# A change to a kernel

A Trainium2 kernel in raw Bass. Each change is traced through the code before it is run; then its result is given, and at the end why.

## The inputs

From the reference program:

~~~python
D_MODEL = 1024
BATCH = 1
SEQ = 1024
DEPTH = 1
N_ATTN_HEADS = 8
HEAD_DIM = 64
ATTN_WIDTH = N_ATTN_HEADS * HEAD_DIM
CONV_GROUPS = 8
CONV_WIDTH = 512
CONV_K = 3
D_FF = 4 * D_MODEL
PLE_DIM = 256
Q_BLOCK = 128
EPS = 1e-6
SPLIT_SIZES = (ATTN_WIDTH, ATTN_WIDTH, ATTN_WIDTH, CONV_WIDTH, CONV_WIDTH, CONV_WIDTH, D_MODEL, D_MODEL)
SPLIT_POINTS = tuple(int(v) for v in np.cumsum(SPLIT_SIZES)[:-1])
D_IN = sum(SPLIT_SIZES)
DEPTH_2 = 2
N_MEM = 256
BLOCK_Q = 128
MIX_WIDTH = D_MODEL
MEM_WIDTH = D_MODEL // 4
MAIN_WIDTH = MIX_WIDTH - MEM_WIDTH
MEM_HEADS = 4
MEM_DIM = MEM_WIDTH // MEM_HEADS
MLA_V = 64
MLA_HEADS = MAIN_WIDTH // MLA_V
MLA_NOPE = 64
MLA_ROPE = 32
MLA_QK = MLA_NOPE + MLA_ROPE
Q_LORA = 384
KV_LORA = 256
ROPE_THETA = 10000.0
MAX_POS_OFFSET = 4096
FOX_DIM = 64
FOX_HEADS = MAIN_WIDTH // FOX_DIM
N_A = (DEPTH_2 + 1) // 2
N_B = DEPTH_2 // 2
A_IN = Q_LORA + KV_LORA + MLA_ROPE + MEM_WIDTH + MIX_WIDTH
_drawn_inputs = setup_inputs
def setup_inputs(seed=0):
    out = dict(first_inputs(seed))
    for name, value in second_inputs(seed + 1).items():
        if name != "x":
            out[name + "_2"] = value
    return out
def setup_inputs(seed=0):
    import zlib
    import numpy as np
    out = dict(_drawn_inputs(seed))
    spreads = {}
    factors = {'g_ple': 8.0,
     'norm_pre_2': 5.145,
     'norm_post_2': 7.744,
     'mem_norm_2': 8.0,
     'q_norm_a_2': 8.0,
     'kv_norm_a_2': 8.0}
    for name, (base, spread) in spreads.items():
        noise = np.random.default_rng([zlib.crc32(name.encode()), seed]).standard_normal(out[name].shape)
        drawn = base * np.exp(spread * noise) if base else spread * noise
        out[name] = __import__('jax').numpy.asarray(drawn.astype(out[name].dtype))
    for name, factor in factors.items():
        out[name] = (out[name] * factor).astype(out[name].dtype)
    return out
~~~

## The kernel

This version passes the check below. Parts that the changes do not touch are left out, as marked.

~~~python
from contextlib import ExitStack
import numpy as np
import concourse.bass as bass
from concourse import mybir
F32 = mybir.dt.float32
F32R = mybir.dt.float32r
I32 = mybir.dt.int32
ALU = mybir.AluOpType
ACT = mybir.ActivationFunctionType
AX = mybir.AxisListType
P = 128
S = 1024
D = 1024
KT = D // P
HALF = 512
# ... lines 16 to 21 left out
MLA_HEADS = 12
FOX_PAIRS = 6
# ... lines 24 to 28 left out
UNITS = 27
C_ID, C_ONE, C_TRI, C_REST = 0, 128, 256, 384
C_MASK01, C_CAP, C_NEG = 512, 768, 1024
C_HEAD = 1536
# ... lines 33 to 39 stand in the diff
V_BGA, V_BGC = 85, 93
V_CONV = 101
V_BF = 113
N_VEC = 114
N_SLABS = {"sb": 3 * SB_PAIRS, "conv": 3 * CONV_TILES, "mix": 3 * KT, "wo": KT,
           "mlp": 4 * (FF // FF_CHUNK), "ple": 2 + KT, "mem": 8,
           "a_in": 2 + 3 + 2 + 1, "mla": MLA_HEADS, "a_gate": KT, "a_out": KT,
           "b_in": 3, "fox": 3 * FOX_PAIRS, "b_gate": KT, "b_out": KT}
TOTAL_SLABS = sum(N_SLABS.values())
# ... lines 49 to 55 left out
        before = self.now(what)
# ... lines 57 to 60 left out
def program(nc, wall, vecs, consts, xt, pt, memt, pos, spill_x, spill_o, spill_out, spill_gate, out):
    ctx = ExitStack()
    def sb(name, shape, dt):
        return ctx.enter_context(nc.sbuf_tensor(name, shape, dt))
    def sem(name):
        return ctx.enter_context(nc.semaphore(name))
    con = sb("con", [P, N_CONST], F32)
    vec = sb("vec", [P, N_VEC], F32)
    tri_r = sb("tri_r", [P, P], F32R)
    rest_r = sb("rest_r", [P, P], F32R)
# ... lines 71 to 77 stand in the diff
    wl = sb("wl", [P, 2, KT, P], F32R)
    with nc.sbuf_tensor("xold_t", [P, KT, S], F32) as xold_t, nc.sbuf_tensor("z_t", [P, KT, S], F32) as z_t:
        pass
    with ExitStack() as second:
        qa2_h, qa2_l, ka2_h, ka2_l = (second.enter_context(nc.sbuf_tensor(n, [P, S], F32R))
                                      for n in ("qa2_h", "qa2_l", "ka2_h", "ka2_l"))
        v1_b = second.enter_context(nc.sbuf_tensor("v1_b", [P, 8, P], F32R))
        vl_a, vl_b = (second.enter_context(nc.sbuf_tensor(n, [P, 8, 64], F32R)) for n in ("vl_a", "vl_b"))
        dg = second.enter_context(nc.sbuf_tensor("dg", [P, 2, HALF], F32R))
        inv = [second.enter_context(nc.sbuf_tensor(f"inv{i}", [P, HALF], F32)) for i in range(2)]
# ... lines 88 to 93 left out
    def at(unit, name, shape, dt, extra=0):
        with ExitStack() as s:
            if unit or extra:
                s.enter_context(nc.sbuf_tensor(name + "_below", [P, unit * UNIT // 4 + extra // 4], F32))
# ... lines 98 to 156 left out
    ka_h, ka_l = at(5, "ka_h", [P, S], F32R), at(6, "ka_l", [P, S], F32R)
    kvf = at(7, "kvf", [P, S], F32)
    v1_a = at(15, "v1_a", [P, 8, P], F32R)
    qa, ka = ((qa_h, qa_l), (qa2_h, qa2_l)), ((ka_h, ka_l), (ka2_h, ka2_l))
# ... lines 161 to 164 left out
    trig = at(18, "trig", [P, S], F32)
    qf = at(19, "qf", [P, S], F32)
    ang = [at(22, "ang0", [P, S], F32), at(19, "ang1", [P, S], F32), at(18, "ang2", [P, S], F32)]
    posi = at(15, "posi", [P, S], I32)
    fkb, fkx, fqb, fqx = ([at(u + 4 * i, f"{n}{i}", [P, S], F32R) for i in range(2)]
# ... lines 170 to 174 left out
    fq_base, fdg = at(1, "fq_base", [P, S], F32), at(2, "fdg", [P, 2, HALF], F32R)
    finv = [at(3, f"finv{i}", [P, HALF], F32, 2048 * i) for i in range(2)]
# ... lines 177 to 182 left out
    ps = ctx.enter_context(nc.psum_tensor("ps", [P, 2, S], F32))
    aux = ctx.enter_context(nc.psum_tensor("aux", [P, 2, HALF], F32))
    row = aux[:, :, :].rearrange("p a b -> p (a b)")
    ob = ctx.enter_context(nc.psum_tensor("ob", [P, 2, HALF], F32))
    init_in, p_in, m_in, pos_in, xold_in = map(sem, ("init_in", "p_in", "m_in", "pos_in", "xold_in"))
    x_in = [sem(f"x_in{k}") for k in range(KT)]
    raw_in, out_in = [sem(f"raw_in{i}") for i in range(2)], [sem(f"out_in{i}") for i in range(4)]
    ot_out, spill_done, end_out = map(sem, ("ot_out", "spill_done", "end_out"))
    w_high, w_split, slab_begun, work_done = map(sem, ("w_high", "w_split", "slab_begun", "work_done"))
    work_free = [sem(f"work_free{i}") for i in range(2)]
    act_end, dve_end, act_chain, dve_chain = map(sem, ("act_end", "dve_end", "act_chain", "dve_chain"))
    const_ready, pads_ready, acc_ready = map(sem, ("const_ready", "pads_ready", "acc_ready"))
    high_ready, tile_ready, tile_split = map(sem, ("high_ready", "tile_ready", "tile_split"))
    sq_ready, sq_used, rt_ready, rs_ready = map(sem, ("sq_ready", "sq_used", "rt_ready", "rs_ready"))
    msq_ready, macc_ready, mstat_done = map(sem, ("msq_ready", "macc_ready", "mstat_done"))
    nt_ready, nh_ready, norm_ready = map(sem, ("nt_ready", "nh_ready", "norm_ready"))
    upd_ready, final_ready = map(sem, ("upd_ready", "final_ready"))
    ln_ready, sp_ready, sph_ready, spl_ready = map(sem, ("ln_ready", "sp_ready", "sph_ready", "spl_ready"))
    tri_done, d_ready, pwh_ready, pwl_ready = map(sem, ("tri_done", "d_ready", "pwh_ready", "pwl_ready"))
    av_done, oh_ready, o_ready = map(sem, ("av_done", "oh_ready", "o_ready"))
    abs_ready, ea_ready, pw_ready, rest_done = map(sem, ("abs_ready", "ea_ready", "pw_ready", "rest_done"))
    z_done, z_free, piece_done, piece_free = map(sem, ("z_done", "z_free", "piece_done", "piece_free"))
    op_left, o_in = map(sem, ("op_left", "o_in"))
    nm_ready, pn_ready, pt_done = map(sem, ("nm_ready", "pn_ready", "pt_done"))
    pth_ready, ptl_ready, oa_done, oa_taken = map(sem, ("pth_ready", "ptl_ready", "oa_done", "oa_taken"))
    table_ready, sin_ready, qn_ready, rope_ready = map(sem, ("table_ready", "sin_ready", "qn_ready", "rope_ready"))
# ... lines 209 to 214 stand in the diff
    qh_ready, ql_ready, kvf_ready, kh_ready, kl_ready, vh_ready, vl_ready = \
        map(sem, ("qh_ready", "ql_ready", "kvf_ready", "kh_ready", "kl_ready", "vh_ready", "vl_ready"))
    fpiece_done, fpiece_free = map(sem, ("fpiece_done", "fpiece_free"))
    ms_done, ms_free = map(sem, ("ms_done", "ms_free"))
    fq_ready, fk_ready, fbias_ready, fqx_ready, fkx_ready, fvh_ready, fvl_ready = \
        map(sem, ("fq_ready", "fk_ready", "fbias_ready", "fqx_ready", "fkx_ready", "fvh_ready", "fvl_ready"))
    gate_out, gate_in = [sem(f"gate_out{i}") for i in range(2)], sem("gate_in")
    silu_ready, mem_o_in, g_made = map(sem, ("silu_ready", "mem_o_in", "g_made"))
# ... lines 223 to 228 left out
    SB_UNITS = []
    for pair in range(SB_PAIRS):
# ... lines 231 to 239 left out
        pair, u = divmod(step, NU // SB_PAIRS)
# ... lines 241 to 251 left out
    def a_units(step):
        return [divmod(u, KT) for u in range(A_UNITS * step, A_UNITS * (step + 1))] if step < MEM_STEPS else []
# ... lines 254 to 257 left out
    B_ACT = {1: "shift", 2: "abs", 3: "exp", 4: "ln", 9: "q", 10: "k", 15: "vt", 16: "v"}
    B_DVE_FIRST = {1: "ones", 5: "out q", 7: "ones v", 9: "out k", 10: "bias row low", 11: "key row", 12: "low q", 13: "out v",
                   16: "other key row"}
# ... lines 261 to 267 stand in the diff
    Y_STEPS = {MLA_LAST + i: m for i, m in ((0, 0), (1, 1), (2, 2), (4, 3), (5, 4), (7, 7), (9, 6))}
    G_STEPS = {2 * N_HT * (p + 1) + AV_LAG + 2: p for p in range(MLA_HEADS // 2 - 1)}
# ... lines 270 to 278 stand in the diff
    FOX_PARTS = {a + i: (piece, *ks) for a, piece in ((0, "v"), (9, "q"), (16, "k"))
                 for i, ks in enumerate(((0, 2), (2, 3), (3, 4), (4, 5), (5, 6), (6, 8)))}
    FOX_PARTS[7] = ("vt", 0, 8)
# ... lines 282 to 284 left out
    def fox_step(step, table):
        pair, c = divmod(step + FOX_AHEAD, 2 * N_HT)
        return (table[c], pair + 1) if c in table and pair + 1 < FOX_PAIRS else (None, 0)
# ... lines 288 to 290 left out
        pair, j = divmod(step, 2 * N_HT)
# ... lines 292 to 298 left out
    LO, HI = slice(0, 64), slice(64, P)
    @block.sync
    def _(sp):
        sp.dma_start(con[:], consts).then_inc(init_in, 16)
# ... lines 303 to 319 left out
    def _(pool):
        def split(s, slab_words):
            loaded, begun, high = slab_words
# ... lines 323 to 326 left out
            pool.wait_ge(w_high, high)
# ... lines 328 to 345 left out
    def _(pe):
# ... lines 347 to 359 left out
        def proj(w, sl, ks, rh, rl, n=S, ready=None, read=None):
# ... lines 361 to 374 left out
        def product(ks, rh, rl, n=S, ready=None, sl=None, read=None):
# ... lines 376 to 379 left out
        def two_products(rh, rl, ready, begun=True, between=None, lead=0, order=tuple(range(KT))):
            if not lead:
                slabs, slots = [slab(), slab()], [work()[1], work()[1]]
            else:
                slabs, slots = [slab()], [work()[1]]
# ... lines 385 to 410 left out
        def transposes(src, n, slab_next=False):
# ... lines 412 to 515 left out
        def logits(u):
            pair, chunk, kb, first, n = SB_UNITS[u]
# ... lines 518 to 539 left out
        def av(u):
            pair, chunk, kb, first, n = SB_UNITS[u]
# ... lines 542 to 563 left out
        for step in range(NU + 3):
# ... lines 565 to 597 left out
        norm_row(S, slab_next=True)
# ... lines 599 to 622 left out
        pe.matmul(ob[:, 1, 0:8], zero_r[:, :].bitcast(F32), ones[:, 0:8], start=True, stop=True,
                  skip_group_check=True).then_inc(slab_begun, 1)
# ... lines 625 to 648 left out
        def mem_scores(layer, n, dst):
# ... lines 650 to 652 left out
            for qi in range(2):
                q0 = c * 256 + qi * P
                (qh, ql), (kh, kl) = [q[:, h % 2, q0:q0 + P] for q in pads[h // 2]], (km_h[layer], km_l[layer])
                for j, (l, r) in enumerate(((qh, kh), (qh, kl), (ql, kh))):
                    m = pe.matmul(dst[:, qi * N_MEM:(qi + 1) * N_MEM], l, r[:, h // 2, :], start=(j == 0), stop=(j == 2),
                                  skip_group_check=True)
# ... lines 659 to 735 left out
        tile_sums(2, S, 1, slab_next=True)
# ... lines 737 to 760 left out
        def latent_kv(h):
            pe.wait_ge(qn_ready, h + 1)
            pe.wait_ge(rope_ready, h + 1)
# ... lines 764 to 774 left out
        def softmax(heads, mx, max_operands, max_ready, parts, parts_ready, value_operands, value_ready, dgs):
            T, M, G = t.take("tiles", heads * N_HT), t.take("maxima", 8 * heads), t.take("sums", 2 * heads)
            def maximum(h, i):
                n, keys = 8 * h + i, (i + 1) * P
                if n > 0:
                    pe.wait_ge(mx_free, M + n)
                if i == 0:
                    max_ready(h)
                q, k = max_operands(h)
                for a, b in widths(keys):
                    pe.matmul(ps[:, mx, a:b], q[:, i * P:(i + 1) * P], k[:, a:b], start=True, stop=(b < keys),
                              skip_group_check=True)
                pe.matmul(ps[:, mx, keys - P:keys], id_r[:, :], neg_q, start=False, stop=True,
                          skip_group_check=True).then_inc(mx_done, 1)
            def scores(u):
                h, i = divmod(u, N_HT)
                c, kb, n0 = HEAD_TILES[i]
                if u >= 2:
                    pe.wait_ge(ph_ready, T + u - 1)
# ... lines 794 to 809 stand in the diff
                g, last = 2 * h + c, kb == 4 * c + 3
                if i == 0:
                    value_ready(h)
                if kb == 0 and g >= 2:
                    pe.wait_ge(ot_made, G + g - 1)
                pe.wait_ge(ph_ready, T + u + 1)
                ph, pl = px_h[u % 4][:, n0:HALF], px_l[u % 4][:, n0:HALF]
                v_ones, v_low = value_operands(h, kb)
                pe.matmul(ob[:, g % 2, n0:HALF], v_ones, ph, start=(kb == 0), stop=False, skip_group_check=True)
                pe.matmul(ob[0:64, g % 2, n0:HALF], v_low, ph, start=False, stop=False, skip_group_check=True)
# ... lines 820 to 835 stand in the diff
                for j, (lw, r) in enumerate(((wh, hh), (wh, hl), (wl, hh))):
                    for a in (0, HALF):
                        m = pe.matmul(ps[:, slot, a:a + HALF], lw[:, sl, k, :], r[:, k, a:a + HALF],
# ... lines 839 to 851 left out
        last_gate(sl, slot, range(5))
        latent_kv(0)
        t.fresh = True
# ... lines 855 to 870 stand in the diff
                    latent_kv(h + 1)
                elif i == 6:
# ... lines 873 to 878 stand in the diff
            if a == 0:
                if number > 0:
                    pe.wait_ge(fpiece_free, number)
# ... lines 882 to 901 left out
        heads = 2 * FOX_PAIRS
        def fox_max_ready(h):
            pe.wait_ge(fq_ready, h + 1)
            pe.wait_ge(fk_ready, h + 1)
            pe.wait_ge(fbias_ready, h + 1)
# ... lines 907 to 913 stand in the diff
        for step in range(-FOX_AHEAD, heads * N_HT + AV_LAG):
            if step == AV_LAG:
# ... lines 916 to 930 stand in the diff
    vcol = lambda c, rows=slice(0, P): vec[rows, c:c + 1]
    ccol = lambda c, rows=slice(0, P): con[rows, c:c + 1]
    @block.scalar
    def _(act):
# ... lines 935 to 943 left out
        def chain(ins):
            ins.then_inc(act_chain, 1)
            act.wait_ge(act_chain, t.next(act_chain))
        def copy(out_, in_, scale=1.0):
            return act.activation(out_, in_, ACT.Copy, scale=scale)
        def take_out(dst, func=ACT.Copy, n=S, **kw):
            w, slot = work()
            act.activation(dst, ps[:, slot, 0:n], func, **kw).then_inc(work_free[slot], 1)
            return w
        def square(src, n=S):
# ... lines 954 to 956 left out
            act.activation(sq[i % 2][:, 0:n], src, ACT.Square).then_inc(sq_ready, 1)
        def roots(n, d, bank=0, late=0):
            act.wait_ge(sq_used, t.now(sq_used) - late)
            act.activation(rt[bank][:, 0:n // P], ob[:, bank, 0:n // P], ACT.Sqrt, bias=ccol(C_EPS), scale=1.0 / d).then_inc(rt_ready, 1)
        def norm_stats(src, ktiles, n, d, ready=None):
# ... lines 962 to 966 left out
        def take_out_with_square(dst):
            w, slot = work()
            square(ps[:, slot, :])
            copy(dst, ps[:, slot, :]).then_inc(work_free[slot], 1)
        def norm_tiles(ktiles, n, dst, between=None, tmp=nt):
            for k in range(ktiles):
                act.wait_ge(nt_ready, t.next(nt_ready))
                copy(dst[:, k, :], tmp[k % 2][:, 0:n]).then_inc(nh_ready, 1)
# ... lines 975 to 979 left out
        def q_pair(q):
            w, slot = work()
            copy(q[LO, 0, :], ps[LO, slot, :], SCALE_64)
            copy(q[HI, 1, :], ps[HI, slot, :], SCALE_64).then_inc(high_ready, 1)
# ... lines 984 to 987 left out
        def sb_take(piece, pair, slot, free):
            if piece == "q":
                q = pads[pair % 2][0]
                copy(q[LO, 0, :], ps[LO, slot, :], SCALE_64)
                copy(q[HI, 1, :], ps[HI, slot, :], SCALE_64).then_inc(high_ready, 1)
            elif piece == "k":
                copy(ks[pair % 2][0][:, :], ps[:, slot, :]).then_inc(high_ready, 1)
# ... lines 995 to 1001 left out
        for step in range(NU + 4):
# ... lines 1003 to 1046 left out
            piece, _, tiles, pair, number = sb_piece(step)
# ... lines 1048 to 1200 left out
        def memory_attention(layer, src, ot, extra):
# ... lines 1202 to 1207 left out
            for step in range(MEM_STEPS + 1):
# ... lines 1209 to 1217 left out
                if step > 0:
# ... lines 1219 to 1221 left out
                    if c == 0 and h == 2:
                        act.wait_ge(ot_out, t.now(ot_out))
                    copy(ot[(LO, HI)[h % 2], c * 256:(c + 1) * 256], ob[0:64, o % 2, 0:256]).then_inc(oa_taken, 1)
                    if c == 3 and h % 2 == 1:
                        act.wait_ge(oa_taken, t.now("oa"))
                        act.dma_start(spill_out[MAIN_TILES + h // 2], ot[:, :]).then_inc(ot_out, 16)
# ... lines 1228 to 1249 left out
        def gates_of_b():
            barrier(act, t, act_end)
            act.wait_ge(ot_out, t.now(ot_out))
# ... lines 1253 to 1257 left out
            for m in range(KT):
# ... lines 1259 to 1262 left out
                copy(y_h[:, m, :], gt_late[m % 2][:, :]).then_inc(high_ready, 1)
# ... lines 1264 to 1273 left out
        act.dma_start(posi[HI, :], pos.partition_broadcast(64)).then_inc(pos_in, 16)
# ... lines 1275 to 1280 left out
        act.activation(trig[HI, :], ang[1][HI, :], ACT.Sin).then_inc(sin_ready, 1)
        roots(S, 384, 0, late=1)
        square(ckv_t[:, 1, :])
        act.wait_ge(ot_out, 32)
        act.wait_ge(gate_out[0], 16 * 3)
# ... lines 1286 to 1293 stand in the diff
            act.wait_ge(q_done, h + 1)
            if h > 0:
                act.wait_ge(ql_ready, h)
            copy(qf[LO, :], ps[LO, LATENT, :], SCALE_MLA).then_inc(qn_ready, 1)
# ... lines 1298 to 1304 stand in the diff
                act.wait_ge(kl_ready, h)
            copy(kvf[:, :], ps[:, LATENT, :]).then_inc(kvf_ready, 1)
        def latent_k_high(h):
            act.wait_ge(kvf_ready, h + 1)
            copy(ka[h % 2][0][LO, :], kvf[LO, :]).then_inc(kh_ready, 1)
        def latent_v_high(h):
# ... lines 1311 to 1323 stand in the diff
                h, i = divmod(u, N_HT)
                g = 2 * h + HEAD_TILES[i][0]
                return g, sums[g % 2][(LO, HI)[h % 2], :]
            def exponential(u):
                n0 = HEAD_TILES[u % N_HT][2]
                act.wait_ge(st_done, T + u + 1)
                if u >= 4:
                    act.wait_ge(pl_ready, T + u - 3)
                act.activation(px[u % 4][:, n0:HALF], aux[:, u % 2, n0:HALF], ACT.Exp).then_inc(ex_ready, 1)
            def high_part(u):
                n0 = HEAD_TILES[u % N_HT][2]
                if u >= 4:
                    act.wait_ge(at_done, T + u - 3)
                act.activation(px_h[u % 4][:, n0:HALF], aux[:, u % 2, n0:HALF], ACT.Exp).then_inc(ph_ready, 1)
            def log_sum(u):
                g, dst = of_chunk(u)
                act.wait_ge(at_done, T + u + 1)
                if g >= 2:
                    act.wait_ge(ot_made, G + g - 1)
                act.activation(dst, ob[HI, g % 2, :], ACT.Ln).then_inc(ls_ready, 1)
            def inverse_sum(u):
# ... lines 1345 to 1350 stand in the diff
                    exponential(step)
                if last_of_chunk(done, heads):
# ... lines 1353 to 1361 stand in the diff
                sent = step - AV_LAG - 3
                if last_of_chunk(sent, heads) and sent % (2 * N_HT) == 2 * N_HT - 1:
                    pair = sent // (2 * N_HT)
                    act.wait_ge(ot_made, G + 4 * pair + 4)
                    act.dma_start(spill_out[pair], ot[:, :]).then_inc(ot_out, 16)
                    t.take(ot_out, 16)
# ... lines 1368 to 1372 left out
        latent_kv(0)
        latent_k_high(0)
        latent_v_high(0)
        evacuated(w7)
# ... lines 1377 to 1387 stand in the diff
                copy(ka2_h[HI, :], ka_h[HI, :].bitcast(F32))
            if step >= 0 and h + 1 < MLA_HEADS and i in parts:
                parts[i](h + 1)
# ... lines 1391 to 1401 left out
        last.then_inc(high_ready, 1)
# ... lines 1403 to 1409 left out
        act.preload_act_table_set("natural_log_exp_and_others")
        def fox_out(piece, pair):
            act.wait_ge(fpiece_done, fox_number(piece, pair) + 1)
# ... lines 1413 to 1419 stand in the diff
            act.wait_ge(fpiece_free, fox_number("vt" if what == "v" else what, pair) + 1)
            if what == "v":
                if h >= 2:
                    act.wait_ge(at_done, fox_base + N_HT * (h - 1))
                copy(fv1[h % 2][:, :, 0:64], fvr[pair % 2][:, :, h % 2 * 64:h % 2 * 64 + 64]).then_inc(fvh_ready, 1)
                return
            if h >= 2:
                act.wait_ge(st_done, fox_base + N_HT * (h - 1))
            if what == "q":
                copy(fqb[h % 2][rows, :], fqr[rows, :]).then_inc(fq_ready, 1)
            else:
                copy(fkb[h % 2][rows, :], fkr[rows, :]).then_inc(fk_ready, 1)
# ... lines 1432 to 1451 left out
        for step in range(-FOX_AHEAD, 2 * FOX_PAIRS * N_HT + AV_LAG + 5):
# ... lines 1453 to 1463 left out
    def _(dve):
# ... lines 1465 to 1476 left out
        def chain(ins):
            dve.wait_ge(dve_chain, link(ins))
        def low(dst, src, hi):
            return dve.tensor_tensor(dst, src, hi.bitcast(F32), ALU.subtract)
        def low_out(dst, hi, slot_src, slot):
            dve.wait_ge(high_ready, t.next(high_ready))
# ... lines 1483 to 1487 left out
        def square_adder(ktiles, late=1, last=None):
            first = t.take("sq", ktiles)
            total = acc if ktiles == KT else cq_acc
            def add(k):
                if k == 1:
# ... lines 1493 to 1495 left out
                    dve.tensor_tensor(total[:, :], sq[first % 2][:, :], sq[(first + 1) % 2][:, :], ALU.add).then_inc(sq_used, 2)
                elif 1 < k < ktiles - late:
                    dve.wait_ge(sq_ready, first + k + 1)
                    dve.wait_ge(sq_used, first + k)
                    dve.tensor_tensor(total[:, :], total[:, :], sq[(first + k) % 2][:, :],
                                      ALU.add).then_inc(last if last is not None and k == ktiles - 1 else sq_used, 1)
            return add
        def add_squares(ktiles):
            add = square_adder(ktiles)
            for k in range(1, ktiles - 1):
                add(k)
        def norm_tiles(src, ktiles, n, gain, hi, lo, between=None, tmp=nt):
            base = t.take(norm_ready, ktiles)
            for k in range(ktiles + 1):
# ... lines 1510 to 1514 left out
                if k > 0:
                    dve.wait_ge(nh_ready, t.next(nh_ready))
                    low(lo[:, k - 1, :], tmp[(k - 1) % 2][:, 0:n], hi[:, k - 1, :]).then_inc(norm_ready, 1)
                    if between:
                        between(k - 1)
        def norm(src, ktiles, n, gain, hi, lo, bank=0):
            norm_row(n, bank)
            norm_tiles(src, ktiles, n, gain, hi, lo)
        def update(ysrc, xsrc, dst, gain, ready=upd_ready, low_part=None, squares=None):
# ... lines 1524 to 1527 left out
            def added(k, linked):
                dve.wait_ge(dve_chain, linked)
                dve.tensor_tensor(dst[:, k, :], xsrc[:, k, :], ysrc[:, k, :], ALU.add).then_inc(ready, 1)
# ... lines 1531 to 1543 left out
        def q_pair(q_high, q_low):
            w, slot = work()
            dve.wait_ge(high_ready, t.next(high_ready))
            for h, rows in ((0, LO), (1, HI)):
                i = dve.scalar_tensor_tensor(out=q_low[rows, h, :], in0=ps[rows, slot, :], scalar=SCALE_64,
                                             in1=q_high[rows, h, :].bitcast(F32), op0=ALU.mult, op1=ALU.subtract)
            i.then_inc(work_free[slot], 1)
        dve.wait_ge(init_in, 32)
        for dst, c in ((tri_r, C_TRI), (rest_r, C_REST), (id_r, C_ID)):
# ... lines 1553 to 1559 stand in the diff
        norm(x_t, KT, S, V_PRE, hh, hl)
        def sb_take(piece, pair, slot, free):
            if piece == "v":
                return
            dve.wait_ge(high_ready, t.next(high_ready))
            if piece == "q":
                q_high, q_low = pads[pair % 2]
                for h, rows in ((0, LO), (1, HI)):
                    i = dve.scalar_tensor_tensor(out=q_low[rows, h, :], in0=ps[rows, slot, :], scalar=SCALE_64,
                                                 in1=q_high[rows, h, :].bitcast(F32), op0=ALU.mult, op1=ALU.subtract)
                i.then_inc(free, 1)
            elif piece == "k":
                low(ks[pair % 2][1][:, :], ps[:, slot, :], ks[pair % 2][0][:, :]).then_inc(free, 1)
# ... lines 1573 to 1578 left out
        for step in range(NU + 4):
            a, m, b = step, step - 1, step - 2
            if 0 <= b < NU:
                pair, chunk, kb, first, n = SB_UNITS[b]
# ... lines 1583 to 1591 left out
            if 0 <= m < NU:
                n = SB_UNITS[m][4]
                dve.wait_ge(sph_ready, m + 1)
                low(sp_l[m % 3][:, :, 0:n], eb[m % 3][:, :, 0:n], sp_h[m % 2][:, :, 0:n]).then_inc(spl_ready, 1)
            if a < NU:
                pair, chunk, kb, first, n = SB_UNITS[a]
# ... lines 1598 to 1613 left out
            if 0 <= b < NU:
                n = SB_UNITS[b][4]
                dve.wait_ge(pwh_ready, b + 1)
                low(pw_l[b % 3][:, :, 0:n], zb[b % 3][:, :, 0:n], pw_h[:, :, 0:n]).then_inc(pwl_ready, 1)
# ... lines 1618 to 1624 left out
            piece, _, tiles, pair, number = sb_piece(step)
# ... lines 1626 to 1829 left out
        def gates_of_b():
            barrier(dve, t, dve_end)
            tiles = 2 * KT
            for m in range(KT):
# ... lines 1834 to 1841 left out
                dve.wait_ge(high_ready, t.next(high_ready))
                low(y_l[:, m, :], g, y_h[:, m, :]).then_inc(tile_split, 1)
# ... lines 1844 to 1877 left out
        chain(dve.tensor_scalar(a1, a1, ccol(C_SHIFT, HI), None, ALU.add))
# ... lines 1879 to 1881 left out
        chain(dve.tensor_tensor(ps[HI, slot, :], ps[HI, slot, :], a_row[HI, :], ALU.mult))
        dve.wait_ge(sin_ready, t.next(sin_ready))
        chain(dve.tensor_scalar(trig[96:P, :], trig[96:P, :], ccol(C_SIGN, slice(96, P)), None, ALU.mult))
        rope(slot, qf).then_inc(work_free[slot], 1)
# ... lines 1886 to 1904 stand in the diff
        def latent_v_low(h):
            dve.wait_ge(vh_ready, h + 1)
# ... lines 1907 to 1913 stand in the diff
                dve.wait_ge(mx_done, M + n + 1)
                if n >= 4:
                    dve.wait_ge(dg_ready, M + n - 3)
                dve.tensor_reduce(nm[:, n % 4:n % 4 + 1], ps[:, mx, 0:(i + 1) * P], AX.X, ALU.max, negate=True).then_inc(mx_free, 1)
            def low_part(u):
                n0 = HEAD_TILES[u % N_HT][2]
                dve.wait_ge(ph_ready, T + u + 1)
                if u >= 4:
# ... lines 1922 to 1930 stand in the diff
                u = step - AV_LAG - 1
                if not last_of_chunk(u, heads):
                    return
                h, i = divmod(u, N_HT)
                c = HEAD_TILES[i][0]
                g, rows = 2 * h + c, (LO, HI)[h % 2]
                dve.wait_ge(inv_ready, G + g + 1)
                if g % 4 == 0:
                    ot_free(g // 4)
                dve.tensor_tensor(ot[rows, c * HALF:(c + 1) * HALF], ob[0:64, g % 2, :], sums[g % 2][rows, :],
                                  ALU.mult).then_inc(ot_made, 1)
            return tile, weighted
# ... lines 1943 to 1948 left out
        def gated(m):
            if m < MAIN_TILES:
                dve.wait_ge(ot_made, 4 * m + 4)
# ... lines 1952 to 1958 left out
        def y_low(m):
            dve.wait_ge(high_ready, t.next(high_ready))
            low(y_l[:, m, :], gate_t[:, m, :], y_h[:, m, :]).then_inc(tile_split, 1)
# ... lines 1962 to 1973 stand in the diff
                parts[i](h + 1)
            weighted(step)
            if step in G_STEPS:
# ... lines 1977 to 1984 left out
        dve.wait_ge(high_ready, t.next(high_ready))
# ... lines 1986 to 1996 left out
        def forget(what):
# ... lines 1998 to 2017 left out
            elif what == "key row":
                key_row(fkb[0], HI)
# ... lines 2020 to 2023 left out
            else:
                move, piece = what.split()
                if move == "out":
# ... lines 2027 to 2033 stand in the diff
            if what == "bias":
                if h >= 2:
                    dve.wait_ge(st_done, fox_base + N_HT * (h - 1))
                dve.tensor_scalar(fqb[h % 2][other, :], fq_base[other, :], ccol(C_HEAD + h, other), None,
                                  ALU.mult).then_inc(fbias_ready, 1)
            elif what == "q":
                dve.wait_ge(fq_ready, h + 1)
                dve.tensor_copy(fqx[h % 2][rows, :], fqb[h % 2][rows, :].bitcast(F32))
                low(fqx[h % 2][other, :], fqr[rows, :], fqb[h % 2][rows, :]).then_inc(fqx_ready, 1)
            elif what == "k":
                dve.wait_ge(fk_ready, h + 1)
                dve.tensor_copy(fkx[h % 2][other, :], fkb[h % 2][rows, :].bitcast(F32))
                low(fkx[h % 2][rows, :], fkr[rows, :], fkb[h % 2][rows, :]).then_inc(fkx_ready, 1)
# ... lines 2047 to 2050 left out
        def fox_out(piece, pair, by_row=f_row):
# ... lines 2052 to 2056 left out
            else:
                if piece == "k":
                    dve.wait_ge(fkx_ready, 2 * pair)
                dst = fkr if piece == "k" else fvt
# ... lines 2061 to 2066 left out
        for step in range(-FOX_AHEAD, 2 * FOX_PAIRS * N_HT + AV_LAG + 2):
# ... lines 2068 to 2084 left out
def tiles_of(w):
    k, m = w.shape[0] // P, w.shape[1] // P
    return w.reshape(k, P, m, P).transpose(2, 1, 0, 3)
def padded(w, cols):
    full = np.zeros((w.shape[0], P), np.float32)
    for at, a, b in cols:
        full[:, at:at + b - a] = w[:, a:b]
    return full
def weight_stream(w_in, w_attn_out, w_conv_out, w_o, w_up, w_down, w_ple_gate, w_ple_proj, w_mem_kv,
                  w_out, w_in_a, w_q_up_a, w_kv_up_a, w_in_b):
    slabs = []
    win = tiles_of(w_in)
    for pair in range(SB_PAIRS):
# ... lines 2098 to 2119 left out
    slabs += list(tiles_of(padded(w_in_a, [(64, 640, 672), (96, 656, 672), (112, 640, 656)])))
    gates_late = list(tiles_of(w_in_a[:, 1696:1952]))
    slabs.append(gates_late[0])
    for h in range(MLA_HEADS):
        q = tiles_of(padded(w_q_up_a, [(0, 96 * h, 96 * h + 96), (96, 96 * h + 80, 96 * h + 96), (112, 96 * h + 64, 96 * h + 80)]))[0]
        kv = tiles_of(w_kv_up_a[:, P * h:P * (h + 1)])[0]
        slabs.append(np.concatenate([q, kv, np.zeros((P, 3, P), np.float32)], 1))
        if h == 0:
# ... lines 2128 to 2134 stand in the diff
    slabs += list(tiles_of(w_in_b[:, 2572:3596])) + list(tiles_of(w_out[1]))
    assert len(slabs) == TOTAL_SLABS
    return np.ascontiguousarray(np.stack(slabs))
def vectors(gains, b_gate, w_conv, b_f):
    v = np.zeros((P, N_VEC), np.float32)
    for at, g in gains:
# ... lines 2141 to 2148 stand in the diff
    i = np.arange(P)
    before = i[:, None] < i[None, :]
    c[:, C_ID:C_ID + P] = np.eye(P)
    c[:, C_ONE:C_ONE + P] = 1.0
    c[:, C_TRI:C_TRI + P] = ~before
    c[:, C_REST:C_REST + P] = before
    c[:, C_MASK01 + P:C_MASK01 + 256] = before
    c[:, C_CAP:C_CAP + P] = NEG
    c[:, C_CAP + P:C_CAP + 256] = np.where(before, -NEG, NEG)
# ... lines 2158 to 2166 stand in the diff
    inv = (np.float32(10000.0) ** (-np.arange(half, dtype=np.float32) / half)).astype(np.float32)
    c[64:, C_INV] = np.tile(inv, 4)
    c[64:96, C_OFF], c[64:96, C_SHIFT] = 0.25, np.pi / 2
# ... lines 2170 to 2200 left out
~~~

## The check

Each version is built for the chip and then run in the instruction-level simulator with its race detector on. The run must end, and the outputs must be finite and agree with the reference within bounds. A version can fail by a data race, a semaphore race, a deadlock, NaN or inf, wrong values, a read of memory that it has not written, or a refusal by the build. The simulator fills memory that was never written with NaN and refuses most reads of bytes that still belong to an earlier tile.

## Change 1, to the kernel above

~~~diff
--- before.py
+++ after.py
@@ -33,7 +33,8 @@
 C_INV, C_OFF, C_SIGN, C_SHIFT = 1548, 1549, 1550, 1551
 C_EPS = 1552
 C_QH, C_QL, C_QONE, C_KH, C_KL, C_KONE = 1553, 1554, 1555, 1556, 1557, 1558
-N_CONST = 1560
+C_FIRST = 1560
+N_CONST = 1592
 V_PRE, V_POST, V_MLP, V_POSTMLP, V_PLE = 0, 8, 16, 24, 32
 V_PRE2, V_POST2, V_MEM = 40, 56, 72
 V_QN, V_KVN = 80, 83
@@ -71,7 +72,7 @@
     id_r = sb("id_r", [P, P], F32R)
     neg_r = sb("neg_r", [P, 2, 256], F32R)
     zero_r = sb("zero_r", [P, P], F32R)
-    ones_r = sb("ones_r", [P, P], F32R)
+    first_r = sb("first_r", [P, 32], F32R)
     neg_flat = neg_r[:, :, :].rearrange("p a b -> p (a b)")
     raw = sb("raw", [P, 2, KT, P], F32)
     wh = sb("wh", [P, 2, KT, P], F32R)
@@ -209,6 +210,7 @@
     rope_made = sem("rope_made")
     row_done, ple_ready, gate_tile = map(sem, ("row_done", "ple_ready", "gate_tile"))
     mx_done, mx_free, dg_ready = map(sem, ("mx_done", "mx_free", "dg_ready"))
+    mrow_done, mrow_ready = map(sem, ("mrow_done", "mrow_ready"))
     st_done, ex_ready, ph_ready, pl_ready, at_done = map(sem, ("st_done", "ex_ready", "ph_ready", "pl_ready", "at_done"))
     ls_ready, inv_ready, ot_made = map(sem, ("ls_ready", "inv_ready", "ot_made"))
     q_done, kv_done, vt_done = map(sem, ("q_done", "kv_done", "vt_done"))
@@ -261,7 +263,7 @@
     B_DVE_LAST = {5: "log", 6: "scan", 7: "high", 8: "low", 9: "bias row", 10: "key base", 11: "bias", 13: "low k"}
     HEAD_TILES = [(c, kb, max(kb * P - c * HALF, 0)) for c in range(2) for kb in range(4 * c + 4)]
     N_HT = len(HEAD_TILES)
-    AV_LAG, MLA_LEAD, FOX_LEAD = 2, 5, 5
+    AV_LAG, LEAD = 2, 5
     LATENT, MLA_MAX, FOX_MAX = 0, 1, 0
     MLA_LAST = (MLA_HEADS - 1) * N_HT
     A_ORDER = (0, 1, 2, 3, 4, 7, 6, 5)
@@ -270,9 +272,18 @@
     G_STEPS.update({MLA_LAST - 2: 7, MLA_LAST - 1: 6})
     G_ORDER = (0, 1, 2, 3, 4, 7, 6, 5)
     FETCH_STEP = MLA_LAST - N_HT + 6
-    def maximum_of(step, lead, heads):
-        h, i = divmod(step + lead, N_HT)
-        return (h, i) if i < 8 and h < heads else (None, None)
+    MAX_AHEAD = {-5: (0, 1), -4: (2,), -3: (3,), -2: (4,), -1: (5,), 0: (6,), 1: (7,)}
+    ROW_AHEAD = {-2: 0, 2: 1}
+    def of_head(step, table, heads, nothing):
+        for h in (max(step, 0) // N_HT, step // N_HT + 1):
+            if h < heads and step - h * N_HT in table:
+                return h, table[step - h * N_HT]
+        return None, nothing
+    def maxima_of(step, heads):
+        h, blocks = of_head(step, MAX_AHEAD, heads, ())
+        return [(h, i) for i in blocks]
+    def row_of(step, heads):
+        return of_head(step, ROW_AHEAD, heads, 0)
     def last_of_chunk(u, heads):
         return 0 <= u < heads * N_HT and HEAD_TILES[u % N_HT][1] == 4 * HEAD_TILES[u % N_HT][0] + 3
     FOX_AHEAD = 5
@@ -794,16 +805,21 @@
                 if i == 0:
                     parts_ready(h)
                 if kb == 0:
-                    pe.wait_ge(dg_ready, M + 8 * h + 4 * c + 4)
+                    pe.wait_ge(mrow_ready, G + 2 * h + c + 1)
                 st = aux[:, u % 2, n0:HALF]
                 for j, (k, q) in enumerate(parts(h)):
-                    pe.matmul(st, k[:, kb * P:(kb + 1) * P], q[:, c * HALF + n0:(c + 1) * HALF],
-                              start=(j == 0), stop=False, skip_group_check=True)
-                m = pe.matmul(st, ones_r[:, :], dgs[:, c, n0:HALF], start=False, stop=(kb < 4 * c), skip_group_check=True)
+                    m = pe.matmul(st, k[:, kb * P:(kb + 1) * P], q[:, c * HALF + n0:(c + 1) * HALF],
+                                  start=(j == 0), stop=(kb < 4 * c and j == len(parts(h)) - 1), skip_group_check=True)
                 if kb >= 4 * c:
                     m = pe.matmul(aux[:, u % 2, n0:n0 + P], neg_q, id_r[:, :], start=False, stop=True,
                                   skip_group_check=True)
                 m.then_inc(st_done, 1)
+            def maxima_row(h, c):
+                pe.wait_ge(dg_ready, M + 8 * h + 4 * c + 4)
+                if c == 0 and h > 0:
+                    pe.wait_ge(ot_made, G + 2 * h - 1)
+                dst = ob[0:32, 0, :] if c == 0 else ps[0:32, mx, HALF:S]
+                pe.matmul(dst, first_r[:, :], dgs[:, c, :], start=True, stop=True, skip_group_check=True).then_inc(mrow_done, 1)
             def values(u):
                 h, i = divmod(u, N_HT)
                 c, kb, n0 = HEAD_TILES[i]
@@ -820,16 +836,17 @@
                 pe.wait_ge(pl_ready, T + u + 1)
                 pe.matmul(ob[:, g % 2, n0:HALF], v_ones, pl, start=False, stop=last,
                           skip_group_check=True).then_inc(at_done, 1)
-            return maximum, scores, values
+            return maximum, maxima_row, scores, values
         def latent_max_ready(h):
             pe.wait_ge(qh_ready, h + 1)
             pe.wait_ge(kh_ready, h + 1)
         def latent_parts_ready(h):
             pe.wait_ge(ql_ready, h + 1)
             pe.wait_ge(kl_ready, h + 1)
-        maximum, scores, values = softmax(
-            MLA_HEADS, MLA_MAX, lambda h: (qa[h % 2][0], ka[h % 2][0]), latent_max_ready,
-            lambda h: [(ka[h % 2][a], qa[h % 2][b]) for a, b in ((0, 0), (0, 1), (1, 0))], latent_parts_ready,
+        maximum, maxima_row, scores, values = softmax(
+            MLA_HEADS, MLA_MAX, lambda h: (qa[h % 2][0][0:96, :], ka[h % 2][0][0:96, :]), latent_max_ready,
+            lambda h: [(ka[h % 2][a][0:rows, :], qa[h % 2][b][0:rows, :]) for a, b, rows in ((0, 0, P), (0, 1, 96), (1, 0, 96))],
+            latent_parts_ready,
             lambda h, kb: (v1[h % 2][:, kb, :], vl[h % 2][:, kb, :]), lambda h: pe.wait_ge(vl_ready, h + 1), dg)
         def last_gate(sl, slot, ks):
             for k in ks:
@@ -855,16 +872,13 @@
         last_gate(sl, slot, range(5, KT)).then_inc(work_done, 1)
         latent_vt(0)
         evacuated(w7)
-        for step in range(-MLA_LEAD, 0):
-            maximum(*maximum_of(step, MLA_LEAD, MLA_HEADS))
-        for step in range(MLA_HEADS * N_HT + AV_LAG):
+        for step in range(-LEAD, MLA_HEADS * N_HT + AV_LAG):
             h, i = divmod(step, N_HT)
-            if h < MLA_HEADS:
+            if 0 <= h < MLA_HEADS:
                 scores(step)
-            mh, mi = maximum_of(step, MLA_LEAD, MLA_HEADS)
-            if mh is not None:
-                maximum(mh, mi)
-            if h + 1 < MLA_HEADS:
+            for block_of in maxima_of(step, MLA_HEADS):
+                maximum(*block_of)
+            if 0 <= h and h + 1 < MLA_HEADS:
                 if i < 3:
                     latent_q(h + 1, i)
                 elif i == 4:
@@ -873,6 +887,9 @@
                     latent_vt(h + 1)
             if step >= AV_LAG:
                 values(step - AV_LAG)
+            rh, rc = row_of(step, MLA_HEADS)
+            if rh is not None:
+                maxima_row(rh, rc)
         output(True)
         def fox_part(piece, a, b, pair):
             number = fox_number(piece, pair)
@@ -907,7 +924,7 @@
         def fox_parts_ready(h):
             pe.wait_ge(fqx_ready, h + 1)
             pe.wait_ge(fkx_ready, h + 1)
-        maximum, scores, values = softmax(
+        maximum, maxima_row, scores, values = softmax(
             heads, FOX_MAX, lambda h: (fqb[h % 2], fkb[h % 2]), fox_max_ready,
             lambda h: [(fkb[h % 2], fqb[h % 2]), (fkx[h % 2], fqx[h % 2])], fox_parts_ready,
             lambda h, kb: (fv1[h % 2][:, kb, :], fvl[:, h % 2, kb, :]), lambda h: pe.wait_ge(fvl_ready, h + 1), fdg)
@@ -916,15 +933,16 @@
                 pe.wait_ge(oa_taken, t.now("oa"))
             if 0 <= step < heads * N_HT:
                 scores(step)
-            if step >= -FOX_LEAD:
-                mh, mi = maximum_of(step, FOX_LEAD, heads)
-                if mh is not None:
-                    maximum(mh, mi)
+            for block_of in maxima_of(step, heads):
+                maximum(*block_of)
             part, pair = fox_step(step, FOX_PARTS)
             if part:
                 fox_part(*part, pair)
             if step >= AV_LAG:
                 values(step - AV_LAG)
+            rh, rc = row_of(step, heads)
+            if rh is not None:
+                maxima_row(rh, rc)
         gates()
         output(False)
         assert t.now("slab") == TOTAL_SLABS, (t.now("slab"), TOTAL_SLABS)
@@ -1286,8 +1304,7 @@
         norm_tiles(3, S, cq_h)
         w6, w7 = t.take("work"), t.take("work")
         act.wait_ge(rope_made, 1)
-        copy(ka_h[64:96, :], qf[64:96, :])
-        copy(ka_h[96:P, :], qf[64:96, :]).then_inc(high_ready, 1)
+        copy(ka_h[64:96, :], qf[64:96, :]).then_inc(high_ready, 1)
         roots(S, 256, 1)
         norm_tiles(2, S, ckv_h)
         def latent_q_nope(h):
@@ -1298,7 +1315,7 @@
         def latent_q_high(h):
             act.wait_ge(qn_ready, h + 1)
             act.wait_ge(rope_ready, h + 1)
-            copy(qa[h % 2][0][:, :], qf[:, :]).then_inc(qh_ready, 1)
+            copy(qa[h % 2][0][0:96, :], qf[0:96, :]).then_inc(qh_ready, 1)
         def latent_kv(h):
             act.wait_ge(kv_done, h + 1)
             if h > 0:
@@ -1311,13 +1328,13 @@
             act.wait_ge(vt_done, h + 1)
             copy(v1[h % 2][:, :, 0:64], ps[:, LATENT, :].rearrange("p (k f) -> p k f", k=8)[:, :, 64:P]).then_inc(vh_ready, 1)
         parts = {2: latent_q_nope, 3: latent_q_high, 4: latent_kv, 5: latent_k_high, 6: latent_v_high}
-        def softmax(heads, lead, dgs, sums):
+        def softmax(heads, mx, dgs, sums, row_dst):
             T, M, G = t.take("tiles", heads * N_HT), t.take("maxima", 8 * heads), t.take("sums", 2 * heads)
             def diagonal(h, i):
                 n = 8 * h + i
                 act.wait_ge(mx_free, M + n + 1)
                 if i % 4 == 0 and h > 0:
-                    act.wait_ge(st_done, T + N_HT * h - (8 if i == 0 else 0))
+                    act.wait_ge(mrow_done, G + 2 * h - 1 + i // 4)
                 act.activation(dgs[:, i // 4, i % 4 * P:(i % 4 + 1) * P], ident, ACT.Identity,
                                scale=nm[:, n % 4:n % 4 + 1]).then_inc(dg_ready, 1)
             def of_chunk(u):
@@ -1345,6 +1362,10 @@
                 g, dst = of_chunk(u)
                 act.wait_ge(ls_ready, G + g + 1)
                 act.activation(dst, dst, ACT.Exp, scale=-1.0).then_inc(inv_ready, 1)
+            def maxima_row(h, c):
+                act.wait_ge(mrow_done, G + 2 * h + c + 1)
+                src = ob[0:32, 0, :] if c == 0 else ps[0:32, mx, HALF:S]
+                copy(row_dst(h)[:, c * HALF:(c + 1) * HALF], src).then_inc(mrow_ready, 1)
             def tile(step):
                 done = step - AV_LAG - 1
                 if 0 <= step < heads * N_HT:
@@ -1353,9 +1374,11 @@
                     log_sum(done)
                 if 0 <= step < heads * N_HT:
                     high_part(step)
-                mh, mi = maximum_of(step, lead, heads) if step >= -lead else (None, None)
-                if mh is not None:
-                    diagonal(mh, mi)
+                rh, rc = row_of(step, heads)
+                if rh is not None:
+                    maxima_row(rh, rc)
+                for block_of in maxima_of(step, heads):
+                    diagonal(*block_of)
                 if last_of_chunk(done, heads):
                     inverse_sum(done)
             def send(step):
@@ -1377,11 +1400,11 @@
         gates_from_dram()
         gate_with_silu(7, w7, gate_t[:, 7, :])
         act.preload_act_table_set("natural_log_exp_and_others")
-        tile, _ = softmax(MLA_HEADS, MLA_LEAD, dg, inv)
+        tile, _ = softmax(MLA_HEADS, MLA_MAX, dg, inv, lambda h: qa[h % 2][0][96:P, :])
         def y_high(m):
             act.wait_ge(g_made, G_ORDER.index(m) + 1)
             copy(y_h[:, m, :], gate_t[:, m, :]).then_inc(high_ready, 1)
-        for step in range(-MLA_LEAD, MLA_HEADS * N_HT + AV_LAG + 5):
+        for step in range(-LEAD, MLA_HEADS * N_HT + AV_LAG + 5):
             h, i = divmod(step, N_HT)
             tile(step)
             if step == 0:
@@ -1413,7 +1436,10 @@
             if pair >= 2:
                 act.wait_ge(fvl_ready, 2 * pair - 2)
             copy(fvr[pair % 2][:, :, :], ps[:, FOX_SLOT, :].rearrange("p (k f) -> p k f", k=8)).then_inc(fpiece_free, 1)
-        fox_tile, fox_send = softmax(2 * FOX_PAIRS, FOX_LEAD, fdg, finv)
+        def fox_row(h):
+            a = 64 * (1 - h % 2) + 32 * (1 - h // 6)
+            return fqb[h % 2][a:a + 32, :]
+        fox_tile, fox_send = softmax(2 * FOX_PAIRS, FOX_MAX, fdg, finv, fox_row)
         fox_base = t.now("tiles") - 2 * FOX_PAIRS * N_HT
         def fox_high(what, h):
             pair, rows = h // 2, (LO, HI)[h % 2]
@@ -1553,7 +1579,7 @@
             dve.tensor_copy(dst[:, :], con[:, c:c + P])
         dve.tensor_copy(neg_flat, con[:, C_NEG:C_NEG + 512])
         dve.memset(zero_r[:, :].bitcast(F32), 0.0)
-        dve.memset(ones_r[:, :].bitcast(F32), 1.0).then_inc(const_ready, 1)
+        dve.tensor_copy(first_r[:, :], con[:, C_FIRST:C_FIRST + 32]).then_inc(const_ready, 1)
         add = square_adder(KT, 0, acc_ready)
         for k in range(1, KT):
             add(k)
@@ -1886,19 +1912,20 @@
         evacuated(w)
         dve.tensor_scalar(trig[HI, :], trig[HI, :], SCALE_MLA, None, ALU.mult).then_inc(rope_made, 1)
         norm(cq_t, 3, S, V_QN, cq_h, cq_l)
+        dve.memset(ka_h[96:P, :].bitcast(F32), 1.0)
         gate_scaled(6, gt_late)
         norm(ckv_t, 2, S, V_KVN, ckv_h, ckv_l, 1)
         def rope_low(high, rest):
             dve.wait_ge(high_ready, t.next(high_ready))
-            low(rest[64:96, :], qf[64:96, :], high[64:96, :])
-            return low(rest[96:P, :], qf[64:96, :], high[64:96, :])
+            return low(rest[64:96, :], qf[64:96, :], high[64:96, :])
         chain(rope_low(ka_h, ka_l))
         def latent_rope(h):
             dve.wait_ge(q_done, h + 1)
-            dve.tensor_tensor(qf[HI, :], ps[HI, LATENT, :], trig[HI, :], ALU.mult).then_inc(rope_ready, 1)
+            chain(dve.tensor_tensor(qf[HI, :], ps[HI, LATENT, :], trig[HI, :], ALU.mult))
+            dve.tensor_tensor(qf[64:96, :], qf[64:96, :], qf[96:P, :], ALU.add).then_inc(rope_ready, 1)
         def latent_q_low(h):
             dve.wait_ge(qh_ready, h + 1)
-            low(qa[h % 2][1][:, :], qf[:, :], qa[h % 2][0][:, :]).then_inc(ql_ready, 1)
+            low(qa[h % 2][1][0:96, :], qf[0:96, :], qa[h % 2][0][0:96, :]).then_inc(ql_ready, 1)
         def latent_k_low(h):
             dve.wait_ge(kh_ready, h + 1)
             low(ka[h % 2][1][LO, :], kvf[LO, :], ka[h % 2][0][LO, :]).then_inc(kl_ready, 1)
@@ -1907,7 +1934,7 @@
             low(vl[h % 2][:, :, :], ps[:, LATENT, :].rearrange("p (k f) -> p k f", k=8)[:, :, 64:P],
                 v1[h % 2][:, :, 0:64]).then_inc(vl_ready, 1)
         parts = {2: latent_rope, 4: latent_q_low, 6: latent_k_low, 7: latent_v_low}
-        def softmax(heads, lead, mx, sums, ot_free):
+        def softmax(heads, mx, sums, ot_free):
             T, M, G = t.take("tiles", heads * N_HT), t.take("maxima", 8 * heads), t.take("sums", 2 * heads)
             def maximum(h, i):
                 n = 8 * h + i
@@ -1922,9 +1949,8 @@
                     dve.wait_ge(at_done, T + u - 3)
                 low(px_l[u % 4][:, n0:HALF], px[u % 4][:, n0:HALF], px_h[u % 4][:, n0:HALF]).then_inc(pl_ready, 1)
             def tile(step):
-                mh, mi = maximum_of(step, lead, heads) if step >= -lead else (None, None)
-                if mh is not None:
-                    maximum(mh, mi)
+                for block_of in maxima_of(step, heads):
+                    maximum(*block_of)
                 if 0 <= step < heads * N_HT:
                     low_part(step)
             def weighted(step):
@@ -1962,12 +1988,12 @@
         def ot_read(pair):
             if pair > 0:
                 dve.wait_ge(g_made, pair)
-        tile, weighted = softmax(MLA_HEADS, MLA_LEAD, MLA_MAX, inv, ot_read)
-        for step in range(-MLA_LEAD, MLA_HEADS * N_HT + AV_LAG + 2):
+        tile, weighted = softmax(MLA_HEADS, MLA_MAX, inv, ot_read)
+        for step in range(-LEAD, MLA_HEADS * N_HT + AV_LAG + 2):
             h, i = divmod(step, N_HT)
             tile(step)
             if step == 0:
-                dve.tensor_copy(ka2_l[HI, :], ka_l[HI, :].bitcast(F32))
+                dve.tensor_copy(ka2_l[64:96, :], ka_l[64:96, :].bitcast(F32))
             if step == 1:
                 dve.memset(v1[1][:, :, 64:P].bitcast(F32), 1.0)
             if step >= 0 and h + 1 < MLA_HEADS and i in parts:
@@ -2027,7 +2053,7 @@
                     fox_out(piece, 0, b_row)
                 else:
                     fox_low(piece, 0)
-        fox_tile, fox_weighted = softmax(2 * FOX_PAIRS, FOX_LEAD, FOX_MAX, finv, lambda pair: dve.wait_ge(ot_out, 64 + 16 * pair))
+        fox_tile, fox_weighted = softmax(2 * FOX_PAIRS, FOX_MAX, finv, lambda pair: dve.wait_ge(ot_out, 64 + 16 * pair))
         fox_base = t.now("tiles") - 2 * FOX_PAIRS * N_HT
         def fox_low(what, h):
             pair, rows, other = h // 2, (LO, HI)[h % 2], (HI, LO)[h % 2]
@@ -2128,7 +2154,7 @@
             slabs.append(gates_late[1])
     slabs += list(tiles_of(w_out[0]))
     slabs += list(tiles_of(w_in_b[:, 2316:2572]))
-    slabs += list(tiles_of(padded(w_in_b, [(16 * q, 2304, 2316) for q in range(8)])))
+    slabs += list(tiles_of(padded(w_in_b, [(8 * q, 2304 + 6 * (q // 4 % 2), 2310 + 6 * (q // 4 % 2)) for q in range(16)])))
     qkv = tiles_of(w_in_b[:, 0:2304])
     for pair in range(FOX_PAIRS):
         slabs += [qkv[6 * i + pair] for i in ((2, 0, 1) if pair else (0, 1, 2))]
@@ -2141,8 +2167,8 @@
         v[:, at:at + g.size // P] = g.reshape(-1, P).T
     v[:, V_BGA:V_BGA + 16] = b_gate.reshape(16, P).T
     v[:, V_CONV:V_CONV + 12] = w_conv.reshape(12, P).T
-    for q in range(8):
-        v[16 * q:16 * q + MLA_HEADS, V_BF] = b_f
+    for q in range(16):
+        v[8 * q:8 * q + 6, V_BF] = b_f[6 * (q // 4 % 2):6 * (q // 4 % 2) + 6]
     return v
 def constants():
     c = np.zeros((P, N_CONST), np.float32)
@@ -2158,9 +2184,10 @@
     key = np.arange(256)
     for qi in range(2):
         c[:, C_NEG + 256 * qi:C_NEG + 256 * (qi + 1)] = np.where(key[None, :] <= i[:, None] + P * qi, 0.0, NEG)
+    c[:, C_FIRST] = 1.0
+    kind = i % 32 // 8
     for h in range(12):
-        c[h::16, C_HEAD + h] = 1.0
-    kind = i // 16 % 4
+        c[(i % 64 // 32 == h // 6) & (i % 8 == h % 6), C_HEAD + h] = 1.0
     c[:, C_QH], c[:, C_QL], c[:, C_QONE] = kind == 0, kind == 1, -1.0 * (kind >= 2)
     c[:, C_KONE], c[:, C_KH], c[:, C_KL] = kind <= 1, kind == 2, kind == 3
     half = 16
~~~

### Trace

1. Diff, in order.
 - Constants: `C_FIRST = 1560`, `N_CONST = 1592`. `ones_r` [P,P] becomes `first_r` [P,32].
 - Semaphores `mrow_done`, `mrow_ready` are added.
 - Schedule: `MAX_AHEAD`, `ROW_AHEAD`, `of_head`, `maxima_of`, `row_of` replace `maximum_of`.
 - PE: `scores` drops the `ones_r` matmul and waits `mrow_ready`. `maxima_row` writes ob[0:32,0,:] or ps[0:32,mx,512:1024]. MLA operands shrink to 96 rows except the high-high product.
 - ACT: `ka_h[96:P]` is no longer copied, `latent_q_high` covers 0:96, `diagonal` waits `mrow_done`, and `maxima_row` copies the row into qa high rows 96:P or into 32 rows of fqb.
 - DVE: `first_r` copy, memset of ka_h[96:P], `rope_low` 64:96 only, a chained add in `latent_rope`, q low 0:96, ka2_l 64:96.
 - Host: forget columns, b_f and C_HEAD are laid out in groups of 8 rows.

2. Space. con grows 32*4 = 128 bytes per partition, and `first_r` saves 96*4 = 384. Net growth is negative.

3. Schedule. N_HT = 4 + 8 = 12. Step -5: `max(step,0)//12` = 0, offset -5, blocks 0 and 1. Steps -4..-1: blocks 2, 3, 4, 5. Step 0: block 6. Step 1: block 7. Step 7: head 0 offset 7 is absent, head 1 offset -5 gives blocks 0 and 1. Step 139 is the last offset 7 (h=11), and head 12 is rejected. Rows fall at 12h-2 and 12h+2. Every block and row occurs once, in order.

4. What does the row matmul compute? `c[:, C_FIRST] = 1.0` and the 31 columns after it are zero, so `first_r.T @ dgs` has the negated maxima in row 0 and zeros in rows 1..31. ka high rows 96:P are 1.0, so the product adds exactly that row. The diagonal was already F32R, so the ACT copy loses nothing further.

5. Is ob bank 0 free at 12h-2? For h>0 `pe.wait_ge(ot_made, G + 2 * h - 1)` means chunk 2h-2, the previous bank-0 chunk, has been consumed. ACT then reads ob[0:32,0,:]. The next PE write there is values(12h) at step 12h+2, and PE has already met `mrow_ready` G+2h+1 in scores(12h). In Fox, h=0 writes at step -2, ahead of the `oa_taken` wait at step AV_LAG. Is memory attention still being read there? The wait on `dg_ready` needs ACT diagonals. The memory copies out of ob are also ACT's, whose queue is strict FIFO, and they lie earlier in its stream as far as printed. The call itself is left out.

6. ps[0:32,mx,512:1024] at 12h+2: `dg_ready` M+8h+8 implies `mx_free` for block 7, so DVE has read the bank. The next head's maxima start at 12h+7, after scores(12h+4) waited `mrow_ready` G+2h+2, so ACT's read has ended too.

7. dgs reuse. Block 0 of head h waits `mrow_done` G+2h-1, which is row (h-1,0). Block 4 waits G+2h, row (h-1,1). With h=1 those are 1 and 2, the right counts.

8. Deadlock? At step -2 PE runs maximum 4, then row 0. ACT runs its row copy, then diagonal 4. Row 0 needs only diagonals 0..3, finished at step -3. Maximum 4 needs `mx_free` M+4, from DVE's block 3, whose nm slot is unused. At 12h+2 ACT issues exponential and high part before its row copy, while PE needs ph and pl of tile 12h before its row. No cycle appears.

9. MLA rows. Does every read row have a writer? High-high reads 0:128: q 0:96 from `latent_q_high`, q 96:P from the row copy per column half before that half's scores. Key 96:P comes from `dve.memset(ka_h[96:P, :].bitcast(F32), 1.0)`, and for ka2 from the ACT copy at step 0. ACT's `norm_tiles(2, S, ckv_h)` waits on `nt_ready` from DVE work after the memset. The low operands stop at row 96, so unwritten ka_l[96:P] is never read.

10. Could the memset hit an older tenant of unit 5? DVE reaches it after `norm(cq_t, ...)`, which waits `nh_ready` from ACT's `norm_tiles(3, ...)`, itself after ACT's `ot_out` and `gate_out` waits. That carries what ACT knew when it formerly wrote those rows.

11. Fox rows. h=0: a = 64+32 = 96. C_HEAD for h<6 selects i%64//32 == 0, rows 64..95, leaving 96..127 zero. Row 96 has kind 0, where C_KONE gives key 1. h=6: a=64, bias in 96..127. h=1: a=32. Maxima blocks 4..7 read query columns 512 upward, untouched by row c=0, and row c=1 follows block 7. DVE's bias for h+2 waits `st_done` through head h. Host columns: q=4 takes 2310:2316 at row 32, agreeing with C_HEAD for h=6..11. The layout is consistent.

12. Operand legality. The matmul output [32,512] fits one bank at start partition 0. K=96 starts at partition 0. ACT's copy from ob[0:32] to rows 96:128 is one input with 32 lanes.

13. `latent_rope`: `dve.tensor_tensor(qf[64:96, :], qf[64:96, :], qf[96:P, :], ALU.add)`. qf is `at(19, "qf", [P, S], F32)`, so SBUF. in0 starts at partition 64, quadrant 2, and in1 at 96, quadrant 3. Is this allowed? The Trainium skill's VectorE page says the compiler back end compares the start partitions of the SBUF inputs of a `tensor_tensor` and refuses it, NCC_IBIR297, when they differ. Does the chain help? It orders the multiply before the add, which is data ordering only. Is either operand in PSUM? No; the multiply moved ps into qf first. The printed neighbours keep equal starts: `low(rest[64:96, :], qf[64:96, :], high[64:96, :])`, `low(fqx[h % 2][other, :], fqr[rows, :], fqb[h % 2][rows, :])`, and the weighted product takes ob from PSUM. The body of `rope` is left out, so how it folds its halves cannot be compared.

14. The arithmetic of that add is right: (q·cos + q'·sin)·k equals the two former products, and `rope_ready` sits on the add. ACT's qn write touches LO only.

15. Weighing. Ordering, bank use, counts and values close. The one open fault is the mixed-start add, which occurs for every head on every schedule and is met at build time, before any simulation. The forecast is that the build refuses the kernel on the two SBUF inputs at partitions 64 and 96. Some doubt remains over whether the build applies this rule.

Verdict before the run: the build refuses it (chance of passing: 17 in 100).

### Result

The version passed the check. It also gave the right result on a Trainium2 chip.

## Why change 1 passed

A near version read memory that it had not written, or went out of bounds:

~~~text
RuntimeError: Attempt to read data for sbuf tensor ka_l (id: 234) accessed memory that's potentially conflicting with
  - ckv_t (line 99, 
~~~

From that version to this one:

~~~diff
--- before.py
+++ after.py
@@ -1994,5 +1994,5 @@
             tile(step)
             if step == 0:
-                dve.tensor_copy(ka2_l[HI, :], ka_l[HI, :].bitcast(F32))
+                dve.tensor_copy(ka2_l[64:96, :], ka_l[64:96, :].bitcast(F32))
             if step == 1:
                 dve.memset(v1[1][:, :, 64:P].bitcast(F32), 1.0)
~~~

The riskiest spot is the set of rows of the low key tile that still have a writer. After the change `rope_low` writes only `low(rest[64:96, :], qf[64:96, :], high[64:96, :])`, and `latent_k_low` writes `LO`. Nothing printed writes `ka_l[96:P]` any more. Those bytes still belong to an earlier tile.

The line that keeps this right is `dve.tensor_copy(ka2_l[64:96, :], ka_l[64:96, :].bitcast(F32))`. The near version differs only there: it copied `HI`, rows 64 to 127. The message names `ka_l` as the tensor read and `ckv_t` as a tile whose bytes conflict. By the code the offending rows are 96 to 127. The deciding rule, a refusal to read another tile's bytes, comes from the check and the message.

Every other reader stops in time: in the printed parts list `(1, 0, 96)` reads the low key to row 96. The full-height product `(0, 0, P)` uses only high tiles. Its key rows are filled by `dve.memset(ka_h[96:P, :].bitcast(F32), 1.0)` and the ACT copy into `ka2_h`, and its query rows by `maxima_row`. The near version's stale rows would thus have reached `ka2_l[96:P]`, which no printed product reads; its effect on a chip is not run.

The trace in hindsight. Steps 13 and 15 went wrong. They took `dve.tensor_tensor(qf[64:96, :], qf[64:96, :], qf[96:P, :], ALU.add)` as a fault and forecast a refusal by the build, with some doubt stated in step 15. The Trainium skill's VectorE page does say the compiler back end refuses a `tensor_tensor` whose SBUF inputs start in different partitions. The build and the chip run disagree with that for this instruction, and nothing printed explains it.

The forecast rested on this build applying the rule, and step 13 left out the hang rule of the same page. By that rule the add is an A, with starts in quadrants 2 and 3. The printed next reads are held: `low_part` reads `px` from quadrant 0 after 2, and `weighted` reads `ob[0:64]` after `ps[HI]`. So the hang clause closes too.

Step 9 concluded that unwritten `ka_l[96:P]` "is never read" from the matmul operands alone. It never visited the `ka2_l` copy, the line that decides the case. The conclusion holds, but its support was incomplete.

To carry over. When a change narrows the rows that a tile's writer fills, check every remaining reader of that tile, whole-half copies into a twin buffer included, not only the matmuls.
